# A change to a kernel

A Trainium2 kernel in Tile for eight cores. Each change is traced through the code before it is run; then its result is given, and at the end why.

## The reference

~~~python
import jax, jax.numpy as jnp
from jax import lax
import numpy as np
D_MODEL = 1024
BATCH = 1
SEQ = 512
DEPTH = 2
MEM_LEN = 256
HEAD_DIM = 64
N_SB_HEADS = 8
N_FOX_HEADS = 8
N_MEM_HEADS = 4
MEM_HEAD_DIM = 128
SB_W = N_SB_HEADS * HEAD_DIM
FOX_W = N_FOX_HEADS * HEAD_DIM
MEM_W = N_MEM_HEADS * MEM_HEAD_DIM
N_BRANCH = 3
IN_W = 3 * SB_W + 3 * FOX_W + N_FOX_HEADS + MEM_W
D_FF = ((8 * D_MODEL // 3 + 127) // 128) * 128
Q_BLOCK = 128
RMS_EPS = 1e-6
kernel_name = 'hybrid_sb_fox_mem_macaron'
def _rmsnorm(t, g):
    t32 = t.astype(jnp.float32)
    t32 = t32 * lax.rsqrt(jnp.mean(t32 * t32, axis=-1, keepdims=True) + RMS_EPS)
    return t32.astype(t.dtype) * g
def _swiglu(t, w_gate, w_up, w_down):
    return (jax.nn.silu(t @ w_gate) * (t @ w_up)) @ w_down
def _split_heads(t, n_heads):
    b, s, _ = t.shape
    return t.reshape(b, s, n_heads, -1).transpose(0, 2, 1, 3)
def _merge_heads(t):
    b, h, s, d = t.shape
    return t.transpose(0, 2, 1, 3).reshape(b, s, h * d)
def _query_blocks(t):
    b, h, s = t.shape[:3]
    t = t.reshape((b, h, s // Q_BLOCK, Q_BLOCK) + t.shape[3:])
    return jnp.moveaxis(t, 2, 0)
def _unblock(o):
    nb, b, h, blk, d = o.shape
    return jnp.moveaxis(o, 0, 2).reshape(b, h, nb * blk, d)
def _stick_breaking_attention(q, k, v):
    b, h, s_len, d = q.shape
    scale = d ** -0.5
    key_pos = jnp.arange(s_len)
    def block(args):
        qb, i = args
        z = jnp.einsum('bhqd,bhkd->bhqk', qb, k).astype(jnp.float32) * scale
        q_pos = i * Q_BLOCK + jnp.arange(Q_BLOCK)
        mask = key_pos[None, :] < q_pos[:, None]
        log_beta = jax.nn.log_sigmoid(z)
        log_not = jnp.where(mask, log_beta - z, 0.0)
        log_between = lax.cumsum(log_not, axis=3, reverse=True) - log_not
        w = jnp.where(mask, jnp.exp(log_beta + log_between), 0.0)
        return jnp.einsum('bhqk,bhkd->bhqd', w.astype(v.dtype), v)
    out = lax.map(block, (_query_blocks(q), jnp.arange(s_len // Q_BLOCK)))
    return _unblock(out)
def _forgetting_attention(q, k, v, log_f):
    b, h, s_len, d = q.shape
    scale = d ** -0.5
    key_pos = jnp.arange(s_len)
    c = lax.cumsum(log_f.astype(jnp.float32), axis=2)
    neg = jnp.finfo(jnp.float32).min
    def block(args):
        qb, cb, i = args
        z = jnp.einsum('bhqd,bhkd->bhqk', qb, k).astype(jnp.float32) * scale
        z = z + cb[..., :, None] - c[..., None, :]
        q_pos = i * Q_BLOCK + jnp.arange(Q_BLOCK)
        mask = key_pos[None, :] <= q_pos[:, None]
        p = jax.nn.softmax(jnp.where(mask, z, neg), axis=-1)
        return jnp.einsum('bhqk,bhkd->bhqd', p.astype(v.dtype), v)
    out = lax.map(block, (_query_blocks(q), _query_blocks(c), jnp.arange(s_len // Q_BLOCK)))
    return _unblock(out)
def _memory_attention(q, k, v):
    z = jnp.einsum('bhqd,bhkd->bhqk', q, k).astype(jnp.float32) * (q.shape[-1] ** -0.5)
    p = jax.nn.softmax(z, axis=-1)
    return jnp.einsum('bhqk,bhkd->bhqd', p.astype(v.dtype), v)
def setup_float32(seed: int = 0) -> dict:
    key = jax.random.key(0)
    ks = jax.random.split(key, 32)
    L = DEPTH
    def w(k, shape, fan_in):
        return jax.random.normal(k, shape, jnp.float32) * (fan_in ** -0.5)
    def gain(k, shape):
        return 1.0 + 0.05 * jax.random.normal(k, shape, jnp.float32)
    return {
        'x': jax.random.normal(ks[0], (BATCH, SEQ, D_MODEL), jnp.float32),
        'mem': jax.random.normal(ks[1], (BATCH, MEM_LEN, D_MODEL), jnp.float32),
        'ffn1_pre_g': gain(ks[2], (L, D_MODEL)),
        'ffn1_post_g': gain(ks[3], (L, D_MODEL)),
        'ffn1_w_gate': w(ks[4], (L, D_MODEL, D_FF), D_MODEL),
        'ffn1_w_up': w(ks[5], (L, D_MODEL, D_FF), D_MODEL),
        'ffn1_w_down': w(ks[6], (L, D_FF, D_MODEL), D_FF),
        'mix_pre_g': gain(ks[7], (L, D_MODEL)),
        'mix_post_g': gain(ks[8], (L, D_MODEL)),
        'w_in': w(ks[9], (L, D_MODEL, IN_W), D_MODEL),
        'b_forget': 2.0 + 0.5 * jax.random.normal(ks[10], (L, N_FOX_HEADS), jnp.float32),
        'mem_norm_g': gain(ks[11], (D_MODEL,)),
        'w_mem_kv': w(ks[12], (L, D_MODEL, 2 * MEM_W), D_MODEL),
        'w_gate': w(ks[13], (L, D_MODEL, N_BRANCH * D_MODEL), D_MODEL),
        'b_gate': 0.02 * jax.random.normal(ks[14], (L, N_BRANCH * D_MODEL), jnp.float32),
        'w_br_sb': w(ks[15], (L, SB_W, D_MODEL), SB_W),
        'w_br_fox': w(ks[16], (L, FOX_W, D_MODEL), FOX_W),
        'w_br_mem': w(ks[17], (L, MEM_W, D_MODEL), MEM_W),
        'w_out': w(ks[18], (L, D_MODEL, D_MODEL), D_MODEL),
        'ffn2_pre_g': gain(ks[19], (L, D_MODEL)),
        'ffn2_post_g': gain(ks[20], (L, D_MODEL)),
        'ffn2_w_gate': w(ks[21], (L, D_MODEL, D_FF), D_MODEL),
        'ffn2_w_up': w(ks[22], (L, D_MODEL, D_FF), D_MODEL),
        'ffn2_w_down': w(ks[23], (L, D_FF, D_MODEL), D_FF),
    }
def reference_float32(x, mem, ffn1_pre_g, ffn1_post_g, ffn1_w_gate, ffn1_w_up, ffn1_w_down,
              mix_pre_g, mix_post_g, w_in, b_forget, mem_norm_g, w_mem_kv, w_gate, b_gate,
              w_br_sb, w_br_fox, w_br_mem, w_out,
              ffn2_pre_g, ffn2_post_g, ffn2_w_gate, ffn2_w_up, ffn2_w_down):
    mem_n = _rmsnorm(mem, mem_norm_g)
    split_at = np.cumsum([SB_W, SB_W, SB_W, FOX_W, FOX_W, FOX_W, N_FOX_HEADS])
    h = x
    for l in range(DEPTH):
        f = _swiglu(_rmsnorm(h, ffn1_pre_g[l]), ffn1_w_gate[l], ffn1_w_up[l], ffn1_w_down[l])
        h = h + 0.5 * _rmsnorm(f, ffn1_post_g[l])
        u = _rmsnorm(h, mix_pre_g[l])
        proj = u @ w_in[l]
        q_sb, k_sb, v_sb, q_fx, k_fx, v_fx, f_logit, q_mem = jnp.split(proj, split_at, axis=-1)
        o_sb = _stick_breaking_attention(_split_heads(q_sb, N_SB_HEADS), _split_heads(k_sb, N_SB_HEADS),
                                         _split_heads(v_sb, N_SB_HEADS))
        log_f = jax.nn.log_sigmoid((f_logit + b_forget[l]).astype(jnp.float32)).transpose(0, 2, 1)
        o_fx = _forgetting_attention(_split_heads(q_fx, N_FOX_HEADS), _split_heads(k_fx, N_FOX_HEADS),
                                     _split_heads(v_fx, N_FOX_HEADS), log_f)
        k_mem, v_mem = jnp.split(mem_n @ w_mem_kv[l], 2, axis=-1)
        o_mem = _memory_attention(_split_heads(q_mem, N_MEM_HEADS), _split_heads(k_mem, N_MEM_HEADS),
                                  _split_heads(v_mem, N_MEM_HEADS))
        g_sb, g_fx, g_mem = jnp.split(jax.nn.sigmoid(u @ w_gate[l] + b_gate[l]), N_BRANCH, axis=-1)
        merged = (g_sb * (_merge_heads(o_sb) @ w_br_sb[l])
                  + g_fx * (_merge_heads(o_fx) @ w_br_fox[l])
                  + g_mem * (_merge_heads(o_mem) @ w_br_mem[l]))
        h = h + _rmsnorm(merged @ w_out[l], mix_post_g[l])
        f = _swiglu(_rmsnorm(h, ffn2_pre_g[l]), ffn2_w_gate[l], ffn2_w_up[l], ffn2_w_down[l])
        h = h + 0.5 * _rmsnorm(f, ffn2_post_g[l])
    return h
_drawn_inputs = setup_float32
def setup_float32(seed=0):
    import zlib
    import numpy as np
    out = dict(_drawn_inputs(seed))
    spreads = {}
    factors = {'mem_norm_g': 5.854, 'b_gate': 7.169}
    for name, (base, spread) in spreads.items():
        noise = np.random.default_rng([zlib.crc32(name.encode()), seed]).standard_normal(out[name].shape)
        drawn = base * np.exp(spread * noise) if base else spread * noise
        out[name] = __import__('jax').numpy.asarray(drawn.astype(out[name].dtype))
    for name, factor in factors.items():
        out[name] = (out[name] * factor).astype(out[name].dtype)
    return out
def setup_inputs():
    return {k: jnp.asarray(v).astype(jnp.bfloat16) for k, v in setup_float32(0).items()}
def reference(**inputs):
    out = reference_float32(**{k: v.astype(jnp.float32) for k, v in inputs.items()})
    return jax.tree.map(lambda v: v.astype(jnp.bfloat16), out)
~~~

## The kernel

This version passes the check below. Parts that the changes do not touch are left out, as marked.

~~~python
# ... lines 1 to 3 stand in the diff
from concourse import mybir
AF = mybir.ActivationFunctionType
ALU = mybir.AluOpType
AX = mybir.AxisListType
BF = mybir.dt.bfloat16
F32 = mybir.dt.float32
ET = mybir.EngineType
GROUPS = [list(range(8))]
CORES = ("core_a", "core_b", "hbm")
HID = 352
HT = (128, 128, 96)
# ... lines 15 to 20 stand in the diff
    return {
        "ffn1_w_gate": col, "ffn1_w_up": col, "ffn1_w_down": row,
        "ffn2_w_gate": col, "ffn2_w_up": col, "ffn2_w_down": row,
# ... lines 24 to 26 left out
def _constants():
# ... lines 28 to 37 left out
    spread[:8] = (np.arange(8)[:, None] == (b // 16))
    packed = np.concatenate([ident, tri_incl, mask_fox, mask_sb, keep_sb, neg_tri, neg_one, spread], 1)
# ... lines 40 to 55 stand in the diff
        s.n, s.succ, s.done, s.path = len(self.steps), [], None, 0.0
        for d in s.deps:
# ... lines 58 to 122 stand in the diff
    packed, same = _constants()
    packed_d = nc.inline_tensor(packed, name="cpacked")
    same_d = nc.inline_tensor(same, name="csame")
    pid = nc.partition_id()
    plan = Planner(dict(ps=8, t512=8, F=4, uc=2, hid=4, G=4, oa=4, S=4, wt=4, PT=3, pn=3, pm=4))
    def PE(cols, fn, deps, **k):
        return plan.add("PE", cols * 0.00053 + 0.02, fn, deps, **k)
    def DV(dur, fn, deps, **k):
        return plan.add("DVE", dur, fn, deps, **k)
    def AC(dur, fn, deps, **k):
# ... lines 133 to 138 stand in the diff
        tc.sbuf_pool(name="act", bufs=4) as ap,
        tc.sbuf_pool(name="persist", bufs=1) as hp,
        tc.psum_pool(name="ps", bufs=8) as pp,
        tc.manual_schedule(engines={ET.PE, ET.DVE, ET.Activation, ET.Pool, ET.SP}),
    ):
        def ps(dt=F32):
            return pp.tile([128, 512 if dt == F32 else 1024], dt, name="ps", tag="ps")
        last_pe = [None]
        def mm(dst, lhsT, rhs, s, e):
            last_pe[0] = nc.tensor.matmul(dst, lhsT, rhs, start=s, stop=e)
        def transpose(dst, src):
            nc.tensor.transpose(dst, src, ident)
        nc.scalar.preload_act_table_set("natural_log_exp_and_others")
        XC = {0: ap.tile([128, 1024], BF, name="xc0", tag="t512", bufs=8)}
# ... lines 153 to 155 left out
        g0 = cp.tile([128, 1024], BF, name="g0")
        nc.scalar.dma_start(out=g0[:], in_=ins["ffn1_pre_g"][0:1, :].partition_broadcast(128).rearrange("p a b -> p (a b)"))
        G = cp.tile([128, 128], F32, name="G")
# ... lines 159 to 172 left out
        def small_loads():
# ... lines 174 to 178 left out
            for i, n in enumerate(gnames):
                nc.gpsimd.dma_start(out=graw[:, i, :, :], in_=ins[n].rearrange("l (q e) -> q l e", q=8))
            nc.gpsimd.dma_start(out=G[:], in_=same_d[:, :])
# ... lines 182 to 187 stand in the diff
            def fn():
                for dst, src in dmas():
                    d = nc.sync.dma_start(out=dst, in_=src)
                    if pace and last_pe[0] is not None:
                        tc.add_manual_dep(
                            d.ins, last_pe[0].ins.name,
                            mybir.DependencyInfo(mybir.DependencyClass.Sync, mybir.DependencyReason.DATA),
                            reason="pace the weight loads")
            s = plan.add("SP", max(0.6, dur * (2.0 if pace else 1.0)), fn, deps, lat=2.2, name=name, rank=rank)
# ... lines 197 to 204 stand in the diff
                t["u"] = wp.tile([128, 8 * HID + 32], BF, name=f"wu{l}{f}", tag="wu", bufs=2)
                t["d"] = wp.tile([128, 3, 1024], BF, name=f"wd{l}{f}", tag="wd", bufs=2)
                for x in "gu":
                    nc.gpsimd.memset(t[x][:, 8 * HID:], 0.0)
                W[l, f] = t
            a = PL(0.3, alloc, deps, lat=0.1)
# ... lines 211 to 226 stand in the diff
            t["qm"] = wqm = wp.tile([128, 8, 128], BF, name=f"wqm{l}")
            t["ga"] = wga = wp.tile([128, 8, 3, 128], BF, name=f"wga{l}")
            t["mk"] = wmk = wp.tile([128, 8, 192], BF, name=f"wmk{l}")
            t["br"] = wbr = wp.tile([128, 3, 4, 128], BF, name=f"wbr{l}")
            t["o"] = wo = wp.tile([128, 1024], BF, name=f"wo{l}")
            braw = wp.tile([128, 4], BF, name=f"braw{l}")
# ... lines 233 to 254 stand in the diff
                for rr in range(0, 8, 4):
                    r["br"].append(load(128 * 512, lambda b=b, n=n, rr=rr: [
# ... lines 257 to 259 left out
        memraw = wp.tile([128, 2, 1024], BF, name="memraw")
        mg = wp.tile([128, 1024], BF, name="mg")
        gains = cp.tile([128, 6, 2, 128], BF, name="gains")
        def gain(i):
            pt = ps()
# ... lines 265 to 267 left out
        H = [hp.tile([128, 128], F32, name=f"H{c}") for c in range(NC)]
        MH = [hp.tile([128, 1], F32, name=f"MH{c}") for c in range(NC)]
        U = [hp.tile([128, 8, 8, 16], BF, name=f"U{c}") for c in range(NC)]
# ... lines 271 to 277 stand in the diff
            cell = {}
            def ld():
                if c:
                    XC[c] = ap.tile([128, 1024], BF, name=f"xc{c}", tag="t512", bufs=8)
                    nc.sync.dma_start(out=XC[c][:], in_=ins["x"][0, c * 128:(c + 1) * 128, :])
            d = [plan.add("SP", 0.8, ld, (), lat=2.0, acq="t512", rank=(250.0, 150.0, 140.0)[c - 1]) if c else PL(0.01, ld, (), lat=3.4, acq="t512")]
            def sq():
                cell["j"] = ap.tile([128, 1024], BF, name="fj", tag="F")
                cell["st"] = ap.tile([128, 3], F32, name="st0", bufs=12)
                nc.scalar.activation(cell["j"][:], XC[c][:], AF.Square, accum_out=cell["st"][:, 0:1])
                act_ln(cell["st"][:, 1:2], cell["st"][:, 0:1], bias=eps[:], scale=1.0 / 1024)
                nc.scalar.activation(cell["st"][:, 2:3], cell["st"][:, 1:2], AF.Exp, scale=-0.5)
            s = AC(1.4, sq, d, acq="F", rel="F")
# ... lines 291 to 298 stand in the diff
                if h == 0:
# ... lines 300 to 316 stand in the diff
            h = PL(0.4, lambda: nc.gpsimd.tensor_copy(H[c][:], XR[:, c, :]), [small], rank=-20)
            def sq():
                cell["j"] = ap.tile([128, 128], F32, name="junk")
                cell["st"] = ap.tile([128, 1], F32, name="sti", bufs=12)
                nc.vector.scalar_tensor_tensor(cell["j"][:], XR[:, c, :], 1.0, XR[:, c, :], op0=ALU.mult, op1=ALU.mult, accum_out=cell["st"][:])
            s = DV(0.25, sq, [small], rank=-20)
            def g():
                cell["p"] = ps()
                mm(cell["p"][:, 0:1], G[:], cell["st"][:], True, True)
            m = PE(128, g, [s], acq=1, rank=-20)
            e = DV(0.1, lambda: nc.vector.tensor_copy(MH[c][:], cell["p"][:, 0:1]), [m], rel=1, rank=-20)
            return [h, e]
        holder = {}
        first_sems = [16]
        def exchange(c, F, deps, post, pre):
            cell = holder[c] = {}
            third = post[0] == 1
            def rs():
                with tc.collective(replica_groups=GROUPS, shared_outs=[FR[c][:], U[c][:]] + ([OA[c][:]] if third else []), shared_ins=[F()[:]], sems=first_sems.pop() if first_sems else 3 if third else 2, stream=f"s{c}") as cc:
                    cell["cc"] = cc
                    r = cc.sems[-1]
                    inc = cc.remote_dma_broadcast_einops(
                        FR[c][:], F()[:], remote_sem=r,
                        reduce="R (S i) (j e) -> S (j i) e", sizes=dict(i=16, j=8), op=ALU.add)
                    cc.wait_inc(r, inc, acquire=[FR[c][:]], acquire_for_writing=[F()[:]])
            s = PL(0.8, rs, deps, lat=4.3, rel="F")
# ... lines 343 to 356 stand in the diff
                n = 3
                def hw():
                    nc.vector.scalar_tensor_tensor(cell["j"][:], H[c][:], 2.0, cell["w"][:], op0=ALU.mult, op1=ALU.mult, accum_out=cell["st"][:, 1:2])
# ... lines 360 to 366 stand in the diff
            sg = PE(256, g, last, acq=1)
            def r1():
# ... lines 369 to 371 left out
            if pre is not None:
# ... lines 373 to 382 left out
                sh = DV(0.22, lambda: nc.vector.scalar_tensor_tensor(
                    H[c][:], cell["w"][:], cell["r"][:, 1:2], H[c][:], op0=ALU.mult, op1=ALU.add), [s1, sm])
                def r2():
                    act_ln(cell["r"][:, 2:3], MH[c][:], bias=eps[:])
                    nc.scalar.activation(cell["r"][:, 3:4], cell["r"][:, 2:3], AF.Exp, scale=-0.5)
# ... lines 388 to 403 stand in the diff
                        U[c][:].rearrange("p r k i -> p r (k i)"), cell["us"][:], remote_sem=cc.sems[-2], repeat="R p f -> S p R f")
                    cc.wait_inc(cc.sems[-2], inc, acquire=[U[c][:]], acquire_for_writing=[cell["us"][:]])
# ... lines 406 to 410 left out
            sh = DV(0.22, hb, [s1])
            full = U[c][:].rearrange("p r k i -> p (r k i)")
            def ag():
# ... lines 414 to 417 left out
                cc.wait_inc(cc.sems[-2], inc, acquire=[U[c][:]], acquire_for_writing=[cell["hb"][:]])
            sa = PL(0.2, ag, [sh], lat=2.6)
# ... lines 420 to 480 stand in the diff
                cell = {}
                def sq(t=t, cell=cell):
                    j = ap.tile([128, 1024], BF, name="fj", tag="F")
                    st = cell["st"] = ap.tile([128, 3], F32, name="st0", bufs=12)
# ... lines 485 to 491 stand in the diff
                    if t == 0:
                        mtc["mt"] = cp.tile([128, 8, 256], BF, name="mt", tag="gm")
                    cell["p"] = ps(BF)
                    for k in range(8):
                        transpose(cell["p"][:, k * 128:(k + 1) * 128], memraw[:, t, k * 128:(k + 1) * 128])
                p = PE(1024, tr, [s] + gdep + ev, acq=1)
                def e(h, t=t, cell=cell):
# ... lines 499 to 505 stand in the diff
                wmk = W[l]["mk"]
                cell = {}
# ... lines 508 to 515 left out
                def e1(l=l, cell=cell):
                    nc.vector.tensor_copy(KM[l][:], cell["p"][:, 0:256])
                    nc.vector.tensor_copy(VM[l][:].rearrange("p t c -> p (t c)"), cell["p"][:, 256:384])
# ... lines 519 to 532 left out
        def mixer(c, l, udep, memdep):
            cell = {"nmm": 1}
            t = W[l]
            wl = WL[l]
            cols = slice(c * 128, c * 128 + 128)
            nk = (c + 1) * 128
# ... lines 539 to 548 left out
                nc.scalar.mul(QF[l][0:64, cols], cell["pq"][64:128, 0:128], 0.125)
            def ev3():
# ... lines 551 to 557 stand in the diff
                cell["uc"] = ap.tile([128, 8, 8, 16], BF, name="uc", bufs=2)
                nc.vector.tensor_copy(cell["uc"][:], U[c][:].rearrange("p r k i -> p k r i"))
            s = DV(0.35, ucopy, udep, acq="uc")
# ... lines 561 to 567 stand in the diff
                nc.scalar.activation(cell["fl"][:, 0:1], cell["pv"][:, 128:129], AF.Exp, scale=-1.0, bias=t["nb"][:, 0:1])
            s = AC(0.2, f1, [p] + wl["nb"])
            def f2():
                a = cell["fl"]
                nc.vector.tensor_scalar(a[:, 0:1], a[:, 0:1], 1e18, None, op0=ALU.min)
                nc.vector.tensor_scalar(a[:, 1:2], cell["pv"][:, 128:129], -1.0, t["nb"][:, 0:1], op0=ALU.mult, op1=ALU.add)
            s2 = DV(0.2, f2, [s])
            sv = DV(0.2, lambda: nc.vector.tensor_copy(V[l][:, c, :], cell["pv"][:, 0:128]), [p, s2], rel=1)
# ... lines 576 to 603 left out
                cell["pm"] = ps()
# ... lines 605 to 607 left out
            def evm():
                cell["qm"] = ap.tile([128, 128], BF, name="qm", bufs=6)
# ... lines 610 to 630 left out
            def z2():
                z = cell["z2"] = ps()
                S = cell["S"]
# ... lines 634 to 644 left out
            def softmax(key, n, scale, p, tag):
                st = {}
                def m1():
                    st["t"] = ap.tile([128, 4], F32, name="smt", bufs=12)
# ... lines 649 to 651 left out
                def m2():
                    st["e"] = ap.tile([128, 512], F32, name="pe", tag="t512", bufs=8)
                    nc.scalar.activation(st["e"][:, 0:n], cell[key][:, 0:n], AF.Exp, bias=st["t"][:, 1:2], scale=scale, accum_out=st["t"][:, 2:3])
                s = AC(0.15 + n * 0.00085, m2, [s], rel=1, acq="t512")
                def m3():
                    nc.vector.reciprocal(st["t"][:, 3:4], st["t"][:, 2:3])
                    cell[key + "p"] = ap.tile([128, 512 if tag == "pn" else 256], BF, name=tag, bufs=3 if tag == "pn" else 4)
# ... lines 659 to 665 left out
            sfx = softmax("zf", nk, 1.0, p, "pn")
            def zm():
                cell["zm"] = ps()
                mm(cell["zm"][:, 0:256], cell["qm"][:], KM[l][:], True, True)
            p = PE(256, zm, [sqm] + memdep, acq=1)
# ... lines 671 to 686 stand in the diff
                    mm(po[0:64, 0:128], V[l][:, kb, 0:64], cell["wt"][:, kb * 128:(kb + 1) * 128], kb == 0, kb == c)
                for kb in range(c + 1):
# ... lines 689 to 711 left out
            sg = []
# ... lines 713 to 742 left out
            ev = two_banks(c, cell, lambda h: [(cell["acc"][:], t["o"][:, h * 512:(h + 1) * 512])], [s] + wl["o"])
            return (lambda: cell["F"]), ev
        load_ffn(0, 1, pace=False)
        gdep = []
        gpe = {}
        for i in range(6):
            def gm(i=i):
                gpe[i] = ps()
                mm(gpe[i][:, 0:256], spread[0:8, :], graw[:, i, :, :].rearrange("p l e -> p (l e)"), True, True)
            p = PE(256, gm, [small], acq=1, rank=-20)
# ... lines 753 to 771 stand in the diff
            if l == 0:
# ... lines 773 to 783 stand in the diff
            if l == 0:
                load_ffn(1, 2, deps=done)
        total = plan.run()
        print("planned", total)
~~~

## The check

Each version is built for the chip and then run in the instruction-level simulator with its race detector on. The run must end, and the outputs must be finite and agree with the reference within bounds. A version can fail by a data race, a semaphore race, a deadlock, NaN or inf, wrong values, a read of memory that it has not written, or a refusal by the build. The simulator fills memory that was never written with NaN and refuses most reads of bytes that still belong to an earlier tile. Tile gives a tile its slot at its first write; tiles of one tag take their slots in the order in which the code first writes them, while other ready work may be reordered; a deadlock over slots is found when the kernel is built.

## Change 1, to the kernel above

~~~diff
--- before.py
+++ after.py
@@ -1,3 +1,5 @@
+import heapq
+import random
 import ml_dtypes
 import numpy as np
 import concourse.bass as bass
@@ -15,6 +17,7 @@
 NEG = -1.0e30
 NC = 4
 SKEW = 5.0
+TRIALS = 1
 def input_shard_spec():
     col = (None, None, CORES)
     row = (None, CORES, None)
@@ -40,16 +43,16 @@
     same = (a % 16 == b % 16).astype(np.float32) / 1024.0
     return packed.astype(ml_dtypes.bfloat16), same.astype(np.float32)
 class Step:
-    __slots__ = ("eng", "dur", "fn", "deps", "acq", "rel", "lat", "succ", "path", "n", "done", "name", "rank", "pri")
+    __slots__ = ("eng", "dur", "fn", "deps", "acq", "rel", "lat", "succ", "path", "n", "done", "name", "rank", "stage")
 class Planner:
     def __init__(self, limits):
         self.steps = []
         self.limits = dict(limits)
-        self.bonus = 0.0
+        self.stage = ("all", None)
     def add(self, eng, dur, fn, deps=(), acq=0, rel=0, lat=0.2, name="", rank=0.0):
         s = Step()
         s.eng, s.dur, s.fn, s.lat, s.name, s.rank = eng, dur, fn, lat, name, rank
-        s.pri = self.bonus
+        s.stage = self.stage
         s.acq = {"ps": acq} if isinstance(acq, int) and acq else dict.fromkeys(acq.split(), 1) if acq else {}
         s.rel = {"ps": rel} if isinstance(rel, int) and rel else dict.fromkeys(rel.split(), 1) if rel else {}
         s.deps = [d for d in deps if d is not None]
@@ -58,65 +61,100 @@
             d.succ.append(s)
         self.steps.append(s)
         return s
+    def simulate(self, pri):
+        order = []
+        left = [len(s.deps) for s in self.steps]
+        at = [0.0] * len(self.steps)
+        ready = {}
+        for s in self.steps:
+            if not s.deps:
+                ready.setdefault(s.eng, []).append(s)
+        free = {}
+        have = dict(self.limits)
+        events = [0.0]
+        t = 0.0
+        rels = []
+        end_all = 0.0
+        while len(order) < len(self.steps):
+            t = heapq.heappop(events)
+            while events and events[0] <= t + 1e-9:
+                t = heapq.heappop(events)
+            while rels and rels[0][0] <= t + 1e-9:
+                for k in heapq.heappop(rels)[2].items():
+                    have[k[0]] += k[1]
+            for eng in sorted(ready):
+                if eng == "NONE":
+                    for s in list(ready[eng]):
+                        if at[s.n] <= t + 1e-9:
+                            ready[eng].remove(s)
+                            order.append((t, s))
+                            for k, v in s.rel.items():
+                                have[k] += v
+                    continue
+                if free.get(eng, 0.0) > t + 1e-9:
+                    continue
+                best = None
+                for s in ready[eng]:
+                    if at[s.n] <= t + 1e-9 and (best is None or pri[s.n] > pri[best.n]):
+                        if all(have[k] >= v for k, v in s.acq.items()):
+                            best = s
+                if best is None:
+                    continue
+                s = best
+                ready[eng].remove(s)
+                order.append((t, s))
+                for k, v in s.acq.items():
+                    have[k] -= v
+                end = t + s.dur
+                free[eng] = end
+                heapq.heappush(events, end)
+                if s.rel:
+                    when = end + (s.lat if eng == "POOL" else 0.15)
+                    heapq.heappush(rels, (when, s.n, s.rel))
+                    heapq.heappush(events, when)
+                done = end + s.lat
+                end_all = max(end_all, done)
+                for x in s.succ:
+                    left[x.n] -= 1
+                    at[x.n] = max(at[x.n], done)
+                    if not left[x.n]:
+                        ready.setdefault(x.eng, []).append(x)
+                        heapq.heappush(events, at[x.n])
+            if not events:
+                return 1e9, order
+        return end_all, order
     def run(self):
         for s in reversed(self.steps):
             s.path = s.dur + s.lat + max((x.path for x in s.succ), default=0.0)
-        for s in self.steps:
-            s.pri += s.path + s.rank
-        left = {s.n: len(s.deps) for s in self.steps}
-        at = {}
-        waiting = {}
-        ready = {s.n: 0.0 for s in self.steps if not s.deps}
-        free = {}
-        rels = []
-        t, have = 0.0, dict(self.limits)
-        remaining = len(self.steps)
-        while remaining:
-            for when, n in [x for x in rels if x[0] <= t + 1e-9]:
-                for k, v in n.items():
-                    have[k] += v
-                rels.remove((when, n))
-            picked = True
-            while picked:
-                picked = False
-                by_eng = {}
-                for n, when in ready.items():
-                    s = self.steps[n]
-                    if when <= t + 1e-9 and free.get(s.eng, 0.0) <= t + 1e-9:
-                        if any(have[k] < v for k, v in s.acq.items()):
-                            continue
-                        b = by_eng.get(s.eng)
-                        if b is None or (s.pri, -s.n) > (b.pri, -b.n):
-                            by_eng[s.eng] = s
-                for s in sorted(by_eng.values(), key=lambda s: -s.pri):
-                    if any(have[k] < v for k, v in s.acq.items()):
-                        continue
-                    picked = True
-                    remaining -= 1
-                    del ready[s.n]
-                    for k, v in s.acq.items():
-                        have[k] -= v
-                    s.fn()
-                    end = t + s.dur
-                    free[s.eng] = end
-                    if s.rel:
-                        rels.append((end + (s.lat if s.eng == "POOL" else 0.15), s.rel))
-                    s.done = end + s.lat
-                    for x in s.succ:
-                        left[x.n] -= 1
-                        at[x.n] = max(at.get(x.n, 0.0), s.done)
-                        if not left[x.n]:
-                            ready[x.n] = at[x.n]
-            nxt = [w for w in ready.values() if w > t + 1e-9]
-            nxt += [w for w in free.values() if w > t + 1e-9]
-            nxt += [w for w, _ in rels if w > t + 1e-9]
-            if remaining:
-                t = min(nxt)
+        base = [s.path + s.rank for s in self.steps]
+        rng = random.Random(1)
+        stages = sorted({s.stage for s in self.steps})
+        best = None
+        cur = {}
+        for k in stages:
+            cur[k] = SKEW * (NC - 1 - k[1]) if k[1] is not None else 0.0
+        noise = [0.0] * len(self.steps)
+        for trial in range(TRIALS):
+            c, nz = dict(cur), noise
+            if trial:
+                if rng.random() < 0.5:
+                    for k in rng.sample(stages, 3):
+                        c[k] += rng.gauss(0, 4.0)
+                else:
+                    nz = list(noise)
+                    for _ in range(25):
+                        nz[rng.randrange(len(nz))] += rng.gauss(0, 6.0)
+            total, order = self.simulate([base[s.n] + c[s.stage] + nz[s.n] for s in self.steps])
+            if best is None or total <= best[0]:
+                best = (total, order)
+                cur, noise = c, nz
+        for t, s in best[1]:
+            s.fn()
         busy = {}
         for s in self.steps:
             busy[s.eng] = busy.get(s.eng, 0) + s.dur
         print("busy", busy, "path", max(s.path for s in self.steps))
-        return t
+        return best[0]
 def kernel(tc, ins, outs):
     nc = tc.nc
     out = outs[0]
@@ -133,6 +171,8 @@
         return plan.add("ACT", dur, fn, deps, **k)
     def PL(dur, fn, deps, **k):
         return plan.add("POOL", dur, fn, deps, **k)
+    def FREE(rel, deps):
+        plan.add("NONE", 0.0, lambda: None, deps, rel=rel, lat=0.0)
     with (
         tc.sbuf_pool(name="const", bufs=1) as cp,
         tc.sbuf_pool(name="wts", bufs=1) as wp,
@@ -182,6 +222,10 @@
             nc.gpsimd.dma_start(out=cst[:, 128:], in_=packed_d[:, 128:])
         small = PL(8.0, small_loads, (), lat=2.0, rank=-50)
         W, WL = {}, {}
+        def rows(w):
+            return w.rearrange("(a m x) c -> a x m c", a=4, x=32)
+        def quarters(tile, src):
+            return [(tile[32 * h:32 * h + 32], src[h]) for h in range(4)]
         last_load = [None]
         def load(nbytes, dmas, deps=(), pace=True, short=False, name="", rank=0.0):
             dur = nbytes / 330e3 * (2 if short else 1)
@@ -197,8 +241,8 @@
             return s
         def load_ffn(l, f, deps=(), pace=True):
             t = {}
-            gs = ins[f"ffn{f}_w_gate"][l].rearrange("(k p) c -> p k c", p=128)
-            us = ins[f"ffn{f}_w_up"][l].rearrange("(k p) c -> p k c", p=128)
+            gs = rows(ins[f"ffn{f}_w_gate"][l])
+            us = rows(ins[f"ffn{f}_w_up"][l])
             ds_ = ins[f"ffn{f}_w_down"][l]
             def alloc():
                 t["g"] = wp.tile([128, 8 * HID + 32], BF, name=f"wg{l}{f}", tag="wg", bufs=2)
@@ -211,16 +255,15 @@
             res = {}
             for x, src in (("g", gs), ("u", us)):
                 res[x] = []
-                n = 2 if pace else 4
-                for h in range(0, 8, n):
-                    res[x].append(load(128 * n * HID * 2, lambda x=x, src=src, h=h: [
-                        (t[x][:, h * HID:(h + n) * HID].rearrange("p (k c) -> p k c", k=n), src[:, h:h + n, :])],
+                for h in range(4):
+                    res[x].append(load(32 * 8 * HID * 2, lambda x=x, src=src, h=h: [
+                        (t[x][32 * h:32 * h + 32, 0:8 * HID].rearrange("p (k c) -> p k c", k=8), src[h])],
                         deps=[a], pace=pace, rank=0.0 if pace else 300.0 if x == "g" else 200.0))
             res["d"] = [load(HT[m] * 2048, lambda m=m: [(t["d"][0:HT[m], m, :], ds_[m * 128:m * 128 + HT[m], :])], deps=[a], pace=pace)
                         for m in range(3)]
             WL[l, f] = res
         def load_mix(l):
-            win = ins["w_in"][l].rearrange("(k p) c -> p k c", p=128)
+            win = rows(ins["w_in"][l])
             t = W[l] = {}
             t["qk"] = wqk = wp.tile([128, 8, 4, 64], BF, name=f"wqk{l}")
             t["v"] = wv = wp.tile([128, 8, 130], BF, name=f"wv{l}")
@@ -233,22 +276,23 @@
             t["nb"] = nb = wp.tile([128, 4], F32, name=f"nb{l}")
             B = 128 * 2 * 8
             r = WL[l] = {}
-            r["qk"] = [load(B * 64, lambda i=i, off=off: [(wqk[:, :, i, :], win[:, :, bass.ds(pid * 64 + off, 64)])], short=True)
+            r["qk"] = [load(B * 64, lambda i=i, off=off: quarters(wqk[:, :, i, :], win[:, :, :, bass.ds(pid * 64 + off, 64)]), short=True)
                        for i, off in enumerate((0, 1536, 512, 2048))]
-            r["v"] = [load(B * 64, lambda: [(wv[:, :, 0:64], win[:, :, bass.ds(pid * 64 + 1024, 64)])], short=True),
-                      load(B * 64, lambda: [(wv[:, :, 64:128], win[:, :, bass.ds(pid * 64 + 2560, 64)])], short=True),
-                      load(B * 32, lambda: [(wv[:, :, 128:129], win[:, :, bass.ds(pid + 3072, 1)])])]
+            r["v"] = [load(B * 64, lambda: quarters(wv[:, :, 0:64], win[:, :, :, bass.ds(pid * 64 + 1024, 64)]), short=True),
+                      load(B * 64, lambda: quarters(wv[:, :, 64:128], win[:, :, :, bass.ds(pid * 64 + 2560, 64)]), short=True),
+                      load(B * 32, lambda: quarters(wv[:, :, 128:129], win[:, :, :, bass.ds(pid + 3072, 1)]))]
             bb = [load(2000, lambda b=b: [(braw[:, 1 + b:2 + b], ins["b_gate"][l, bass.ds(pid * 128 + b * 1024, 128)].unsqueeze(1))])
                   for b in range(3)]
             bb.append(load(2000, lambda: [(braw[:, 0:1], ins["b_forget"][l:l + 1, bass.ds(pid, 1)].partition_broadcast(128).rearrange("p a b -> p (a b)"))]))
             r["nb"] = [PL(0.2, lambda: nc.gpsimd.tensor_scalar(nb[:], braw[:], -1.0, None, op0=ALU.mult), bb)]
-            r["qm"] = [load(B * 128, lambda: [(wqm[:], win[:, :, bass.ds((pid // 2) * 128 + 3080, 128)])], short=True)]
-            gs = ins["w_gate"][l].rearrange("(k p) c -> p k c", p=128)
-            r["ga"] = [load(B * 128, lambda b=b: [(wga[:, :, b, :], gs[:, :, bass.ds(pid * 128 + b * 1024, 128)])], short=True)
-                       for b in range(3)]
+            r["qm"] = [load(B * 64, lambda h=h: quarters(wqm[:], win[:, :, :, bass.ds((pid // 2) * 128 + 3080, 128)])[2 * h:2 * h + 2], short=True)
+                       for h in range(2)]
+            gs = rows(ins["w_gate"][l])
+            r["ga"] = [load(B * 64, lambda b=b, h=h: quarters(wga[:, :, b, :], gs[:, :, :, bass.ds(pid * 128 + b * 1024, 128)])[2 * h:2 * h + 2], short=True)
+                       for b in range(3) for h in range(2)]
             r["ga"].append(r["nb"][0])
             ms = ins["w_mem_kv"][l].rearrange("(k p) c -> p k c", p=128)
-            r["mk"] = [load(B * 128, lambda: [(wmk[:, :, 0:128], ms[:, :, bass.ds((pid // 2) * 128, 128)])], short=True),
+            r["mk"] = [*[load(B * 64, lambda h=h: [(wmk[:, 4 * h:4 * h + 4, 0:128], ms[:, 4 * h:4 * h + 4, bass.ds((pid // 2) * 128, 128)])], short=True) for h in range(2)],
                        load(B * 64, lambda: [(wmk[:, :, 128:192], ms[:, :, bass.ds(pid * 64 + 512, 64)])], short=True)]
             r["br"] = []
             for b, n in enumerate(("w_br_sb", "w_br_fox", "w_br_mem")):
@@ -271,7 +315,7 @@
         FR = [hp.tile([128, 128], BF, name=f"FR{c}") for c in range(NC)]
         OA = [hp.tile([128, 4, 3, 128], BF, name=f"OA{c}") for c in range(NC)]
         def uk(c, k):
-            return U[c][:, :, k, :]
+            return U[c][:, :, (k % 4) * 2 + k // 4, :]
         def act_ln(dst, src, **k):
             nc.scalar.activation(dst, src, AF.Ln, **k)
         def first_norm(c):
@@ -291,8 +335,12 @@
             def sc(h):
                 if h == 0:
                     cell["u"] = ap.tile([128, 1024], BF, name="u0", tag="uc", bufs=2)
-                q = slice(h * 512, h * 512 + 512)
-                nc.vector.scalar_tensor_tensor(cell["u"][:, q], XC[c][:, q], cell["st"][:, 2:3], g0[:, q], op0=ALU.mult, op1=ALU.mult)
+                for a in (2 * h, 2 * h + 1):
+                    q = slice(a * 256, a * 256 + 256)
+                    nc.vector.scalar_tensor_tensor(
+                        cell["u"][:].rearrange("p (m a x) -> p m a x", a=4, x=32)[:, :, a, :],
+                        XC[c][:, q].rearrange("p (m x) -> p m x", x=32), cell["st"][:, 2:3],
+                        g0[:, q].rearrange("p (m x) -> p m x", x=32), op0=ALU.mult, op1=ALU.mult)
             a = DV(0.65, lambda: sc(0), [s], acq="uc")
             b = DV(0.65, lambda: sc(1), [s, a], rel="t512")
             def tr(h):
@@ -300,17 +348,18 @@
                     cell["p"] = ps(BF)
                 for k in range(4 * h, 4 * h + 4):
                     transpose(cell["p"][:, k * 128:(k + 1) * 128], cell["u"][:, k * 128:(k + 1) * 128])
-            ta = PE(512, lambda: tr(0), [a], acq=1)
+            ta = PE(512, lambda: tr(0), [a, b], acq=1)
             tb = PE(512, lambda: tr(1), [b, ta], rel="uc")
             def ev(h):
-                dst = U[c][:].rearrange("p r k i -> p k r i")[:, 4 * h:4 * h + 4]
+                dst = U[c][:].rearrange("p r (b f) i -> p f b r i", f=2)[:, h]
                 src = cell["p"][:, h * 512:(h + 1) * 512].rearrange("p (k r i) -> p k r i", k=4, r=8)
                 if h:
                     nc.vector.tensor_copy(dst, src)
                 else:
                     nc.scalar.copy(dst, src)
             ea = AC(0.5, lambda: ev(0), [ta, tb])
-            eb = DV(0.6, lambda: ev(1), [tb, ea], rel=1)
+            eb = DV(0.4, lambda: ev(1), [tb])
+            FREE("ps", [ea, eb])
             return [ea, eb]
         def shard_init(c):
             cell = {}
@@ -343,14 +392,14 @@
             f = FR[c]
             def w():
                 cell["w"] = ap.tile([128, 128], F32, name="w")
-                cell["st"] = ap.tile([128, 3], F32, name="st", bufs=12)
                 cell["j"] = ap.tile([128, 128], F32, name="junk")
                 nc.vector.tensor_tensor(cell["w"][:], f[:], gains[:, post[0], post[1], :], op=ALU.mult)
             sw = DV(0.2, w, [s] + gdep)
             def f2():
+                cell["st"] = ap.tile([128, 3], F32, name="st", bufs=12)
                 j = ap.tile([128, 128], F32, name="junka")
                 nc.scalar.activation(j[:], f[:], AF.Square, accum_out=cell["st"][:, 0:1])
-            sf2 = AC(0.3, f2, [s, sw] if False else [s, sw])
+            sf2 = AC(0.3, f2, [s])
             last = [sf2]
             n = 1
             if pre is not None:
@@ -360,7 +409,7 @@
                 def w2():
                     j = ap.tile([128, 128], F32, name="junka")
                     nc.scalar.activation(j[:], cell["w"][:], AF.Square, accum_out=cell["st"][:, 2:3])
-                last += [DV(0.22, hw, [sw]), AC(0.3, w2, [sw])]
+                last += [DV(0.22, hw, [sw, sf2]), AC(0.3, w2, [sw, sf2])]
             def g():
                 cell["p"] = ps()
                 mm(cell["p"][:, 0:n], G[:], cell["st"][:, 0:n], True, True)
@@ -388,16 +437,10 @@
                 s2 = AC(0.4, r2, [sm])
                 def us():
                     cell["u"] = ap.tile([128, 128], BF, name="u", bufs=6)
+                    cell["us"] = ap.tile([128, 128], BF, name="us", bufs=6)
                     nc.vector.scalar_tensor_tensor(cell["u"][:], H[c][:], cell["r"][:, 3:4], gains[:, pre[0], pre[1], :], op0=ALU.mult, op1=ALU.mult)
-                su = DV(0.22, us, [sh, s2])
-                def tr():
-                    cell["pt"] = ps(BF)
-                    transpose(cell["pt"][:, 0:128], cell["u"][:])
-                st = PE(128, tr, [su], acq=1)
-                def ev():
-                    cell["us"] = ap.tile([128, 128], BF, name="us", bufs=6)
-                    nc.vector.tensor_copy(cell["us"][:], cell["pt"][:, 0:128])
-                se = DV(0.2, ev, [st], rel=1)
+                    nc.vector.transpose(cell["us"][:], cell["u"][:])
+                se = DV(0.45, us, [sh, s2])
                 def ag():
                     cc = cell["cc"]
                     inc = cc.remote_dma_broadcast_einops(
@@ -420,61 +463,67 @@
             return [plan.add("SP", 0.6, lambda: nc.sync.dma_start(out=out[0, c * 128:(c + 1) * 128, :], in_=full), [sa], lat=2.0)]
         def two_banks(c, cell, lhs_rhs, deps, key="F"):
             ev = []
+            last_m = None
             for h in range(2):
                 def m(h=h):
+                    if not h:
+                        cell["F"] = ap.tile([128, 1024], BF, name="F")
                     cell[f"pf{h}"] = pt = ps()
                     todo = lhs_rhs(h)
                     for i, (a, b) in enumerate(todo):
                         mm(pt[:], a, b, i == 0, i == len(todo) - 1)
-                p = PE(512 * cell["nmm"], m, deps, acq=1, rel="hid" if cell["nmm"] == 3 and h else "")
+                p = last_m = PE(512 * cell["nmm"], m, deps + [last_m], acq="ps" if h else "ps F", rel="hid" if cell["nmm"] == 3 and h else "")
                 def e(h=h):
-                    if "F" not in cell:
-                        cell["F"] = ap.tile([128, 1024], BF, name="F")
                     d = cell["F"][:, h * 512:(h + 1) * 512]
                     if h:
                         nc.scalar.copy(d, cell[f"pf{h}"][:])
                     else:
                         nc.vector.tensor_copy(d, cell[f"pf{h}"][:])
-                ev.append((AC if h else DV)(0.5 if h else 0.6, e, [p] + ev, rel=1, acq="" if h else "F"))
+                ev.append((AC if h else DV)(0.5 if h else 0.6, e, [p], rel=1))
             return ev
         def ffn(c, l, f, udep):
             cell = {"nmm": 3}
             wl = WL[l, f]
-            def proj(kind, m):
-                if m == 0:
-                    cell[kind] = ps()
+            def proj(kind, m, bank, col):
+                if col == 0:
+                    cell[bank] = ps()
                 w = W[l, f][kind]
                 for k in range(8):
-                    mm(cell[kind][:, m * 128:(m + 1) * 128], w[:, k * HID + m * 128:k * HID + (m + 1) * 128], uk(c, k), k == 0, k == 7)
+                    mm(cell[bank][:, col:col + 128], w[:, k * HID + m * 128:k * HID + (m + 1) * 128], uk(c, k), k == 0, k == 7)
             sg = []
-            for kind in "gu":
-                for m in range(3):
-                    sg.append(PE(1024, lambda kind=kind, m=m: proj(kind, m), udep + wl[kind] + sg[-1:], acq=1 if m == 0 else 0))
-            def e1():
-                cell["e"] = ap.tile([128, 384], F32, name="e", tag="t512", bufs=8)
-                nc.scalar.activation(cell["e"][:], cell["g"][:, 0:384], AF.Exp, scale=-1.0)
-            s = AC(0.4, e1, [sg[2]], acq="t512")
-            s = DV(0.25, lambda: nc.vector.tensor_scalar(cell["e"][:], cell["e"][:], 1e18, None, op0=ALU.min), [s])
-            def e2():
-                act_ln(cell["e"][:], cell["e"][:], bias=1.0)
-                nc.scalar.activation(cell["e"][:], cell["e"][:], AF.Exp, scale=-1.0)
-            s = AC(0.8, e2, [s])
-            def e3():
-                nc.vector.tensor_tensor(cell["e"][:], cell["e"][:], cell["g"][:, 0:384], op=ALU.mult)
-            s = DV(0.45, e3, [s], rel=1)
-            def e4():
-                cell["h"] = ap.tile([128, 384], BF, name="hid")
-                nc.vector.tensor_tensor(cell["h"][:], cell["e"][:], cell["u"][:, 0:384], op=ALU.mult)
-            s = DV(0.45, e4, [s, sg[5]], rel="ps t512", acq="hid")
+            for kind, m, bank, col in (("g", 0, "A", 0), ("g", 1, "A", 128), ("g", 2, "B", 0), ("u", 2, "B", 128), ("u", 0, "C", 0), ("u", 1, "C", 128)):
+                sg.append(PE(1024, lambda kind=kind, m=m, bank=bank, col=col: proj(kind, m, bank, col),
+                             udep + wl[kind] + sg[-1:], acq="" if col else "ps hid" if bank == "A" else "ps"))
+            def silu(bank, n, dep, up, updep, m0):
+                def e1():
+                    if bank == "A":
+                        cell["h"] = ap.tile([128, 384], BF, name="hid")
+                    cell["e" + bank] = ap.tile([128, 512], F32, name="e", tag="t512", bufs=8)
+                    nc.scalar.activation(cell["e" + bank][:, 0:n], cell[bank][:, 0:n], AF.Exp, scale=-1.0)
+                s = AC(0.06 + n * 0.00085, e1, [dep], acq="t512")
+                s = DV(0.06 + n * 0.00055, lambda: nc.vector.tensor_scalar(cell["e" + bank][:, 0:n], cell["e" + bank][:, 0:n], 1e18, None, op0=ALU.min), [s])
+                def e2():
+                    e = cell["e" + bank][:, 0:n]
+                    act_ln(e, e, bias=1.0)
+                    nc.scalar.activation(e, e, AF.Exp, scale=-1.0)
+                s = AC(0.12 + n * 0.0017, e2, [s])
+                def e3():
+                    e = cell["e" + bank][:, 0:n]
+                    nc.vector.tensor_tensor(e, e, cell[bank][:, 0:n], op=ALU.mult)
+                s = DV(0.06 + n * 0.00105, e3, [s], rel="ps" if bank == "A" else "")
+                def e4():
+                    nc.vector.tensor_tensor(cell["h"][:, m0:m0 + n], cell["e" + bank][:, 0:n], cell[up][:, 256 - n if bank == "B" else 0:256], op=ALU.mult)
+                return DV(0.06 + n * 0.00105, e4, [s, updep], rel="ps t512")
+            hs = [silu("A", 256, sg[1], "C", sg[5], 0), silu("B", 128, sg[3], "B", sg[3], 256)]
             ev = two_banks(c, cell, lambda h: [(cell["h"][0:HT[m], m * 128:(m + 1) * 128],
                                                 W[l, f]["d"][0:HT[m], m, h * 512:(h + 1) * 512]) for m in range(3)],
-                           [s] + wl["d"])
+                           hs + wl["d"])
             return (lambda: cell["F"]), ev
         KM = [wp.tile([128, 256], BF, name=f"km{l}") for l in range(2)]
         VM = [wp.tile([128, 2, 64], BF, name=f"vm{l}") for l in range(2)]
         mtc = {}
         def mem_setup():
-            d1 = load(128 * 4096, lambda: [(memraw[:], ins["mem"][0].rearrange("(t p) d -> p t d", p=128))])
+            d1 = [load(128 * 2048, lambda t=t: [(memraw[:, t, :], ins["mem"][0, t * 128:(t + 1) * 128, :])]) for t in range(2)]
             d2 = load(128 * 2048, lambda: [(mg[:], ins["mem_norm_g"][:].unsqueeze(0).partition_broadcast(128).rearrange("p a b -> p (a b)"))])
             ev = []
             for t in range(2):
@@ -485,7 +534,7 @@
                     nc.scalar.activation(j[:], memraw[:, t, :], AF.Square, accum_out=st[:, 0:1])
                     act_ln(st[:, 1:2], st[:, 0:1], bias=eps[:], scale=1.0 / 1024)
                     nc.scalar.activation(st[:, 2:3], st[:, 1:2], AF.Exp, scale=-0.5)
-                s = AC(1.4, sq, [d1], acq="F", rel="F")
+                s = AC(1.4, sq, [d1[t]], acq="F", rel="F")
                 s = DV(1.2, lambda t=t, cell=cell: nc.vector.scalar_tensor_tensor(
                     memraw[:, t, :], memraw[:, t, :], cell["st"][:, 2:3], mg[:], op0=ALU.mult, op1=ALU.mult), [s, d2])
                 def tr(t=t, cell=cell):
@@ -499,7 +548,8 @@
                     (nc.scalar.copy if h else nc.vector.tensor_copy)(
                         mtc["mt"][:, 4 * h:4 * h + 4, t * 128:(t + 1) * 128], cell["p"][:, h * 512:(h + 1) * 512].rearrange("p (k c) -> p k c", k=4))
                 a = DV(0.6, lambda e=e: e(0), [p])
-                b = AC(0.5, lambda e=e: e(1), [p, a], rel=1)
+                b = AC(0.5, lambda e=e: e(1), [p])
+                FREE("ps", [a, b])
                 ev += [a, b]
             res = []
             for l in range(2):
@@ -551,7 +601,8 @@
                 nc.vector.tensor_copy(KF[l][0:64, cols], cell["pq"][64:128, 128:256])
             a1 = DV(0.2, ev1, [p])
             a2 = AC(0.4, ev2, [p])
-            a3 = DV(0.2, ev3, [p, a1, a2], rel=1)
+            a3 = DV(0.2, ev3, [p])
+            FREE("ps", [a1, a2, a3])
             sbk = [a1, a2, prev.get(("ks", l))]
             prev["ks", l] = a2
             def ucopy():
@@ -561,7 +612,7 @@
             def pv():
                 cell["pv"] = ps()
                 for k in range(8):
-                    mm(cell["pv"][:, 0:129], cell["uc"][:, k, :, :].rearrange("p r i -> p (r i)"), t["v"][:, k, 0:129], k == 0, k == 7)
+                    mm(cell["pv"][:, 0:129], cell["uc"][:, (k % 4) * 2 + k // 4, :, :].rearrange("p r i -> p (r i)"), t["v"][:, k, 0:129], k == 0, k == 7)
             p = PE(1040, pv, [s] + wl["v"], acq=1, rel="uc")
             def f1():
                 cell["fl"] = ap.tile([128, 4], F32, name="fl", bufs=12)
@@ -671,16 +722,17 @@
             smm = softmax("zm", 256, 128.0 ** -0.5, p, "pm")
             def tr():
                 cell["pt"] = ps(BF)
+                cell["PT"] = ap.tile([128, 768], BF, name="PT", bufs=3)
                 for kb in range(c + 1):
                     transpose(cell["pt"][:, kb * 128:(kb + 1) * 128], cell["zfp"][:, kb * 128:(kb + 1) * 128])
                 for kb in range(2):
                     transpose(cell["pt"][:, nk + kb * 128:nk + (kb + 1) * 128], cell["zmp"][:, kb * 128:(kb + 1) * 128])
-            p = PE(nk + 256, tr, [sfx, smm], acq=1, rel="pn pm")
+            p = PE(nk + 256, tr, [sfx, smm], acq="ps PT", rel="pn pm")
             def evt():
-                cell["PT"] = ap.tile([128, 768], BF, name="PT", bufs=3)
                 nc.vector.tensor_copy(cell["PT"][:, 0:nk], cell["pt"][:, 0:nk])
-            e1 = DV(0.06 + nk * 0.00105, evt, [p], acq="PT")
-            e2 = AC(0.3, lambda: nc.scalar.copy(cell["PT"][:, nk:nk + 256], cell["pt"][:, nk:nk + 256]), [p, e1], rel=1)
+            e1 = DV(0.06 + nk * 0.00105, evt, [p])
+            e2 = AC(0.3, lambda: nc.scalar.copy(cell["PT"][:, nk:nk + 256], cell["pt"][:, nk:nk + 256]), [p])
+            FREE("ps", [e1, e2])
             def av1():
                 cell["po"] = po = ps()
                 for kb in range(c + 1):
@@ -753,19 +805,19 @@
             gdep.append(DV(0.35, lambda i=i: nc.vector.tensor_scalar(
                 gains[:, i, :, :].rearrange("p l e -> p (l e)"), gpe[i][:, 0:256],
                 0.5 if i in (1, 5) else 1.0, None, op0=ALU.mult), [p], rel=1, rank=-20))
-        def each():
+        def each(name):
             for c in range(NC):
-                plan.bonus = SKEW * (NC - 1 - c)
+                plan.stage = (name, c)
                 yield c
-            plan.bonus = 0.0
-        ud = [first_norm(c) for c in each()]
-        hd = [shard_init(c) for c in each()]
+            plan.stage = ("all", None)
+        ud = [first_norm(c) for c in each("n")]
+        hd = [shard_init(c) for c in each("i")]
         load_mix(0)
         load_ffn(0, 2)
         md = None
         for l in range(2):
             done = []
-            for c in each():
+            for c in each(f"f1{l}"):
                 F, ev = ffn(c, l, 1, ud[c])
                 done += ev
                 ud[c] = exchange(c, F, ev + (hd[c] if l == 0 else []), (1, l), (2, l))
@@ -773,11 +825,11 @@
                 load_ffn(1, 1, deps=done)
                 load_mix(1)
                 md = mem_setup()
-            for c in each():
+            for c in each(f"m{l}"):
                 F, ev = mixer(c, l, ud[c], md[l])
                 ud[c] = exchange(c, F, ev, (3, l), (4, l))
             done = []
-            for c in each():
+            for c in each(f"f2{l}"):
                 F, ev = ffn(c, l, 2, ud[c])
                 done += ev
                 ud[c] = exchange(c, F, ev, (5, l), (0, l + 1) if l == 0 else None)
~~~

### Trace

1. The hunks in order:
   - The planner becomes `simulate(pri)`, which builds an order; the `fn`s are called afterwards. `TRIALS = 1`, stages replace the bonus, and a `NONE` engine serves `FREE`.
   - `rows`/`quarters` re-deal rows of `w_in`, `w_gate` and the FFN gate/up weights over partitions. `uk` is re-indexed.
   - `first_norm` permutes columns and splits its evacuation.
   - `exchange`: `st` moves to `f2`, `sf2` drops `sw`, and the PE transpose becomes `nc.vector.transpose`.
   - `two_banks`: `F` is acquired on PE.
   - `ffn`: banks A, B, C and an early `hid`.
   - `mem_setup`, `a3`, `PT`: looser evacuation dependences.

2. Weight layout. `rows` is `"(a m x) c -> a x m c"` with a=4, x=32, so m=8. `quarters` puts `src[h]` at `tile[32*h:32*h+32]`. Partition 32a+x, block m therefore holds feature 256a+32m+x. For gate/up, dst `[32, 8, 352]` equals `src[h]`, and four loads cover all 128 partitions. Columns 2816 to 2847 still come from the memset. Shapes close.

3. Do activations arrive in that order from the DVE transpose? `u` has partition j*16+i and column e, feature 128j+e. The Trainium skill's VectorE page says this transpose works on independent 32×32 blocks, so each block stays in place. Partition 32A+16f+i, column 32B+y goes to partition 32A+y, column 32B+16f+i. There j=2A+f, so the feature is 256A+128f+32B+y. Matching 256a+32m+x gives a=A, x=y, m=4f+B. The 16-column slot is 2B+f.

   `uk` uses `(k % 4) * 2 + k // 4`: k=0 gives slot 0, k=5 (f=1, B=1) gives 3, k=7 gives 7. Each equals 2B+f. The broadcast `p f -> S p R f` keeps slot order. `pv` applies the same index to `uc`, whose copy keeps slots. Matches.

4. The first norm takes the other path. `u` column m*128+a*32+x receives `XC` column 256a+32m+x. Transpose of block k=m puts a and x on partition 32a+x. `ev(h)` writes `"p r (b f) i -> p f b r i"[:, h]`, slot 2b+h, from PSUM blocks 4h+b. That is m=4f+B again. Both halves feed every block, and `ta` now waits on `[a, b]`. `mt` and `w_mem_kv` both keep `(k p)`, so memory attention stays consistent.

5. FFN banks. Order is g0,g1 in A, g2,u2 in B, u0,u1 in C; every 8-matmul group finishes before the next starts in its bank. A later start clears bits over the bank but not data, and no earlier group accumulates again. `silu("A",256)` waits on `sg[1]`, B on `sg[3]`, and A's `e4` on `sg[5]`. The slice evaluates to 128:256 for B (u2) and 0:256 for A (u0,u1). `hid` columns 0:256 and 256:384 are filled before `two_banks`, which waits on both. Each of `e3` and `e4` has only one PSUM input.

6. Can B's `e4` use `cell["h"]` before A's `e1` creates it? Both `e1` steps run on ACT, need one `t512`, and share a stage. A is ready earlier and has the longer path (n=256), so it is picked first. Closed. Releases: A by `e3`, B by its `e4`, C by A's `e4`; three acquired, three released. `hid` is acquired with A and released by the second down matmul.

7. Slots. An acquire is granted only after the releasing step stands in `order`, so readers of the old tile are emitted before a new first write. `F` gets its acquire at `m(0)`, ahead of `e(0)`; `last_m` orders h=1 after it. `PT` likewise at `tr`. `FREE` runs after both evacuations. `NONE` sorts after DVE and ACT but before PE; it returns only `ps`, and the printed steps that take `ps` are on PE, so no acquire misses that instant. Holders of A or B need only `t512` (8) to proceed, so no circular hold appears.

8. Removed `[p, a]` orderings: ACT and DVE may now read one PSUM bank (`pt`, `pq`, the first-norm bank, the `mem_setup` bank) without a planned edge. Is that a collision? Tile orders any two engines' accesses to one bank of one tensor, reads included. Destinations are disjoint. Closed.

9. Exchange. `hw` and `w2` wait on `sw` and `sf2`, so `st` and `w` exist. With `pre` None, `last=[sf2]`, and `sw` has no successor in the printed lines, while `hb` depends on `[s1]` alone. If `hb` consumes `cell["w"]` (its body is left out), its emission before `sw` would be a missing key. `sw` becomes ready with `sf2`; `hb` comes after ACT, PE and the `r1` chain, more than a microsecond later. `sw` has a short path, so it needs one free DVE moment there. In the last FFN phase PE costs about 5 µs per chunk against about 2 µs of DVE, so an idle moment is likely. It is not certain, yet probably harmless.

10. Remaining edges: `stages` sorts because `"all"` occurs once, so None is never compared. `mk`, `qm`, `ga` remain lists. `us` writes `u` and then transposes it on DVE; Tile supplies that wait. `e` is 2 KiB, the same as the largest other `t512` tiles.

11. Nothing found is a certain fault. The riskiest access is the block-transposed `us` read through `uk`, closed by `(k % 4) * 2 + k // 4` against `rows`. The residual doubts are the unchained `sw` of step 9 and unprinted lines. The forecast is a pass.

Verdict before the run: it passes the check (chance of passing: 80 in 100).

### Result

The version passed the check.

## Why change 1 passed

A near version gave wrong values:

~~~text
AssertionError: relative error 2.784137e-01 > 2e-2
assert 0.27841365966453974 < 0.02
~~~

From that version to this one:

~~~diff
--- before.py
+++ after.py
@@ -613,5 +613,5 @@
                 cell["pv"] = ps()
                 for k in range(8):
-                    mm(cell["pv"][:, 0:129], cell["uc"][:, k, :, :].rearrange("p r i -> p (r i)"), t["v"][:, k, 0:129], k == 0, k == 7)
+                    mm(cell["pv"][:, 0:129], cell["uc"][:, (k % 4) * 2 + k // 4, :, :].rearrange("p r i -> p (r i)"), t["v"][:, k, 0:129], k == 0, k == 7)
             p = PE(1040, pv, [s] + wl["v"], acq=1, rel="uc")
             def f1():
~~~

The version holds because every contraction over the model features now uses one row order on both operands. It could most easily have broken in `pv`, the one reader of `U` that goes through the copy `uc` rather than through `uk`.

The changed weights put feature 256a+32m+x on partition 32a+x, block m, by `"(a m x) c -> a x m c"` and `quarters`. The 32×32 block transpose in `us` leaves block m=4f+B in 16-column slot 2B+f. So `t["v"][:, k, 0:129]` must meet slot `(k % 4) * 2 + k // 4`, which `pv` reads and `uk` returns.

The near version differs in that line alone: it reads `cell["uc"][:, k, :, :]`. Only k=0 and k=7 map to themselves; k=1 to 6 pair the weights of one feature block with the activations of another. The product, which fills `V` and the forget logit in column 128, is finite but wrong, and the message reports relative error 2.784137e-01 against 2e-2. Nothing is unwritten or unordered there, so only the comparison sees it.

The Trainium skill's TensorE page gives the deciding rule: a matmul computes `lhsT.T @ rhs`, so it sums over matching partitions, and the loop over `k` adds the blocks. Both operands therefore need the same permutation. That the transpose stays within 32×32 blocks is a skill page's statement.

On a chip. No chip run of this version is shown, and a pass in the simulator leaves that open.

The trace in hindsight. Step 3 decided it: it derives slot 2B+f from the block transpose and checks both `uk` and `pv`, the line the near version lacks. Recounted, k=5 gives slot 3 and k=7 gives 7.

Step 7 stands: "NONE" sorts after "ACT" and "DVE" and before "PE", "POOL" and "SP", and every printed step that takes `ps` is on PE. Step 1 is inexact in "splits its evacuation": `first_norm` already split it over ACT and DVE, and the change drops the wait of `eb` on `ea` and returns the bank through `FREE`.

Step 9 rested on the left-out body of `hb` and a guess about idle DVE time; the pass settles that this order built. Step 8 left no doubt open: it closed the shared banks on Tile's ordering of two engines within one bank, and the pass does not contradict it.

To carry over. When a change permutes the contraction rows of a weight, list every reader of the matching activation, copies included, and check each block index against the new order for a few values of k.
